# A change to a kernel

A Trainium2 kernel in Tile. Each change is traced through the code before it is run; then its result is given, and at the end why.

## The inputs

From the reference program:

~~~python
D_MODEL = 1024
BATCH = 1
SEQ = 1024
DEPTH = 2
N_A_LAYERS = DEPTH // 2
N_B_LAYERS = DEPTH - N_A_LAYERS
GDN_HEADS = 8
GDN_DK = 128
GDN_DV = 128
GDN_KDIM = GDN_HEADS * GDN_DK
GDN_VDIM = GDN_HEADS * GDN_DV
QKV_DIM = 2 * GDN_KDIM + GDN_VDIM
GDN_PROJ_DIM = QKV_DIM + GDN_VDIM + 2 * GDN_HEADS
CONV_WIDTH = 4
CHUNK = 64
SB_HEADS = 8
SB_DH = D_MODEL // SB_HEADS
SB_DIM = SB_HEADS * SB_DH
Q_BLOCK = 128
D_FF = -(-8 * D_MODEL // (3 * 256)) * 256
EPS = 1e-6
kernel_name = "yoco_gated_deltanet_stick_breaking"
_drawn_inputs = setup_inputs
def setup_inputs(seed: int = 0) -> dict:
    key = jax.random.key(seed)
    ks = jax.random.split(key, 17)
    f32 = jnp.float32
    def dense(k, shape, fan_in, scale=1.0):
        return jax.random.normal(k, shape, f32) * (scale * fan_in ** -0.5)
    def gain(k, shape):
        return 1.0 + 0.02 * jax.random.normal(k, shape, f32)
    out_scale = (2 * DEPTH) ** -0.5
    x = jax.random.normal(ks[0], (BATCH, SEQ, D_MODEL), f32)
    attn_norm = gain(ks[1], (DEPTH, D_MODEL))
    ffn_norm = gain(ks[2], (DEPTH, D_MODEL))
    gdn_w_in = dense(ks[3], (N_A_LAYERS, D_MODEL, GDN_PROJ_DIM), D_MODEL)
    gdn_conv_w = jax.random.normal(ks[4], (N_A_LAYERS, CONV_WIDTH, QKV_DIM), f32) * CONV_WIDTH ** -0.5
    gdn_a_log = jnp.log(jax.random.uniform(ks[5], (N_A_LAYERS, GDN_HEADS), f32, 1.0, 16.0))
    dt = jnp.exp(jax.random.uniform(ks[6], (N_A_LAYERS, GDN_HEADS), f32,
                                    math.log(1e-3), math.log(1e-1)))
    gdn_dt_bias = dt + jnp.log(-jnp.expm1(-dt))
    gdn_o_gain = gain(ks[7], (N_A_LAYERS, GDN_DV))
    gdn_w_out = dense(ks[8], (N_A_LAYERS, GDN_VDIM, D_MODEL), GDN_VDIM, out_scale)
    kv_norm = gain(ks[9], (D_MODEL,))
    w_kv = dense(ks[10], (D_MODEL, 2 * SB_DIM), D_MODEL)
    k_gain = gain(ks[11], (SB_DH,))
    sb_w_q = dense(ks[12], (N_B_LAYERS, D_MODEL, SB_DIM), D_MODEL)
    sb_q_gain = gain(ks[13], (N_B_LAYERS, SB_DH))
    sb_w_out = dense(ks[14], (N_B_LAYERS, SB_DIM, D_MODEL), SB_DIM, out_scale)
    ffn_w_gu = dense(ks[15], (DEPTH, D_MODEL, 2 * D_FF), D_MODEL)
    ffn_w_down = dense(ks[16], (DEPTH, D_FF, D_MODEL), D_FF, out_scale)
    return {"x": x, "attn_norm": attn_norm, "ffn_norm": ffn_norm,
            "gdn_w_in": gdn_w_in, "gdn_conv_w": gdn_conv_w, "gdn_a_log": gdn_a_log,
            "gdn_dt_bias": gdn_dt_bias, "gdn_o_gain": gdn_o_gain, "gdn_w_out": gdn_w_out,
            "kv_norm": kv_norm, "w_kv": w_kv, "k_gain": k_gain,
            "sb_w_q": sb_w_q, "sb_q_gain": sb_q_gain, "sb_w_out": sb_w_out,
            "ffn_w_gu": ffn_w_gu, "ffn_w_down": ffn_w_down}
def setup_inputs(seed=0):
    import zlib
    import numpy as np
    out = dict(_drawn_inputs(seed))
    spreads = {}
    factors = {'attn_norm': 5.203,
     'ffn_norm': 4.965,
     'gdn_o_gain': 8.0,
     'kv_norm': 23.269,
     'k_gain': 22.451,
     'sb_q_gain': 22.782}
    for name, (base, spread) in spreads.items():
        noise = np.random.default_rng([zlib.crc32(name.encode()), seed]).standard_normal(out[name].shape)
        drawn = base * np.exp(spread * noise) if base else spread * noise
        out[name] = __import__('jax').numpy.asarray(drawn.astype(out[name].dtype))
    for name, factor in factors.items():
        out[name] = (out[name] * factor).astype(out[name].dtype)
    return out
~~~

## The kernel

This version passes the check below. Parts that the changes do not touch are left out, as marked.

~~~python
from contextlib import ExitStack
import concourse.bass as bass
import concourse.tile as tile
from concourse import mybir
from concourse.masks import make_identity
from concourse._compat import with_exitstack
F32 = mybir.dt.float32
F32R = mybir.dt.float32r
U8 = mybir.dt.uint8
AF = mybir.ActivationFunctionType
ALU = mybir.AluOpType
AX = mybir.AxisListType
PSUM = bass.MemoryType.PSUM
DRAM = bass.MemoryType.DRAM
P = 128
EPS = 1e-6
@with_exitstack
def yoco_kernel(
    ctx: ExitStack,
    tc: tile.TileContext,
    x: bass.AP,
    attn_norm: bass.AP,
# ... lines 23 to 35 left out
    ffn_w_gu: bass.AP,
    ffn_w_down: bass.AP,
    out: bass.AP,
):
    nc = tc.nc
    act, dve, pool, pe, sp = nc.scalar, nc.vector, nc.gpsimd, nc.tensor, nc.sync
    x2, out2 = x[0], out[0]
    S, D = x2.shape
    NT = S // P
    KT = D // P
    H = gdn_a_log.shape[1]
    CW = gdn_conv_w.shape[1]
    NU = gdn_conv_w.shape[2] // P
    FF = ffn_w_down.shape[1]
    NF = FF // P
    HB = S // 2
    NTH = NT // 2
    DK = P
    def pool_(name, bufs=1, space=None):
        kw = {} if space is None else {"space": space}
        return ctx.enter_context(tc.tile_pool(name=name, bufs=bufs, **kw))
    cpool = pool_("cpool")
# ... lines 58 to 61 left out
    def u_tile():
        return pu.tile([P, HB], F32, tag="u", name="ups")
    def i_tile(shape=(P, 4, P)):
        return pi.tile(list(shape), F32, tag="i", name="ips")
    def n_tile(shape=(P, S)):
        return main.tile(list(shape), F32, tag="n", name="n", bufs=4)
    def x_tile(dt=F32R):
        return main.tile([P, HB], dt, tag="x", name="x", bufs=4 * KT)
    def bc(ap, n=P):
        return ap.unsqueeze(2).broadcast_to([ap.shape[0], ap.shape[1], n])
    ident = cpool.tile([P, P], F32, name="ident")
    make_identity(nc, ident)
    ones = cpool.tile([P, 1], F32, name="ones")
    pool.memset(ones, 1.0)
    mhalf = cpool.tile([P, 4], F32, name="mhalf")
# ... lines 77 to 94 left out
    convc = cpool.tile([P, NR1], F32, name="convc")
    gains = cpool.tile([P, NR2], F32, name="gains")
    dve.tensor_copy(convc, vps[:, 0, :NR1])
    dve.tensor_copy(gains, vps[:, 1, :NR2])
    def gain_cols(i, j, n):
        return gains[:, offs[i] + j * n : offs[i] + (j + 1) * n]
# ... lines 101 to 103 left out
    g_k = gain_cols(4, 0, 1)
    og_half = cpool.tile([P, 1], F32, name="og_half")
    dve.tensor_scalar(og_half, gain_cols(3, 0, 1), 0.5, None, op0=ALU.mult)
    g_q = cpool.tile([P, 1], F32, name="g_q")
    dve.tensor_scalar(g_q, gain_cols(5, 0, 1), float(P) ** -0.5, None, op0=ALU.mult)
    def split(raw, tag, bufs, shape=None, where=None):
        shape = list(raw.shape) if shape is None else shape
        where = main if where is None else where
        hi = where.tile(shape, F32R, tag=tag, name=tag + "h", bufs=bufs)
        lo = where.tile(shape, F32R, tag=tag, name=tag + "l", bufs=bufs)
        act.copy(hi, raw)
        dve.tensor_tensor(lo, raw, hi, op=ALU.subtract)
        return hi, lo
    def raw_tile(shape):
        return main.tile(shape, F32, tag="raw", name="raw", bufs=2)
    def col_unit(w2, c0, gain=None):
        raw = raw_tile([P, KT, P])
        sp.dma_start(raw, w2[:, c0 : c0 + P].rearrange("(kt p) c -> p kt c", p=P))
        if gain is not None:
            pool.tensor_tensor(raw, raw, bc(gain), op=ALU.mult)
        return split(raw, "w", 4)
    def row_unit(w2, r, tag, bufs, where):
        raw = raw_tile([P, D])
        sp.dma_start(raw, w2[r * P : (r + 1) * P, :])
        return split(raw, tag, bufs, where=where)
    def proj_steps(xT, w, take, m=P):
        wh, wl = w
        for hf in range(2):
            o = u_tile()[:m]
            for kt in range(KT):
                xh, xl = xT[hf][kt]
                pe.matmul(o, wh[:, kt, :m], xh, start=kt == 0, stop=False)
                pe.matmul(o, wh[:, kt, :m], xl, start=False, stop=False)
                pe.matmul(o, wl[:, kt, :m], xh, start=False, stop=kt == KT - 1)
                yield 642
            take(hf, slice(hf * HB, (hf + 1) * HB), o)
    class Lookahead:
        def __init__(self, units, load):
            self.todo, self.load, self.ready = list(units), load, []
            self.fill(2)
        def fill(self, n):
            while len(self.ready) < n and self.todo:
                self.ready.append(self.load(self.todo.pop(0)))
        def get(self):
            w = self.ready.pop(0)
            self.fill(1)
            return w
    def run(gen):
        for _ in gen:
            pass
    def proj(*args, **kw):
        run(proj_steps(*args, **kw))
    def merge(*streams):
        streams = [[g, max(total, 1), 0] for g, total in streams]
        while streams:
            st = min(streams, key=lambda v: v[2] / v[1])
            try:
                st[2] += next(st[0])
            except StopIteration:
                streams.remove(st)
    class Norm:
        def __init__(self, gain):
            self.gain, self.xT, self.hn = gain, [], []
        def tile(self, ht):
            n = n_tile()
            ss = main.tile([P, 1], F32, tag="nss", name="nss", bufs=4)
            act.activation(n, ht, AF.Square, accum_out=ss)
            pool.tensor_scalar(ss, ss, 1.0 / D, EPS, op0=ALU.mult, op1=ALU.add)
            pool.tensor_tensor(ss, ss, mhalf[:, 0:1], op=ALU.pow)
            dve.tensor_scalar(n, ht, ss, None, op0=ALU.mult)
            self.hn.append(n)
            if len(self.hn) == NTH:
                self.half()
        def half(self):
            part = []
            for kt in range(KT):
                ps = i_tile()
                for j in range(NTH):
                    pe.transpose(ps[:, j, :], self.hn[j][:, kt * P : (kt + 1) * P], ident)
                xh, xl = x_tile(), x_tile()
                psf = ps.rearrange("p a b -> p (a b)")
                if self.gain is None:
                    act.copy(xh, psf)
                    dve.tensor_tensor(xl, psf, xh, op=ALU.subtract)
                else:
                    g = self.gain[:, kt : kt + 1]
                    act.activation(xh, psf, AF.Copy, scale=g)
                    dve.scalar_tensor_tensor(xl, psf, g, xh, op0=ALU.mult, op1=ALU.subtract)
                part.append((xh, xl))
            self.xT.append(part)
            self.hn = []
# ... lines 195 to 210 left out
    def load_rows(src):
        acc = []
        for t in range(NT):
            acc.append([x_tile(F32) for _ in range(2)])
            for nh in range(2):
                sp.dma_start(acc[t][nh], src[t * P : (t + 1) * P, nh * HB : (nh + 1) * HB])
        return acc
    def out_group(oT, w2, heads, put):
        hid, ws = [], []
        for hd in heads:
            raw = raw_tile([P, S])
            sp.dma_start(raw, oT[hd])
            parts = []
            for hf in range(2):
                src = raw[:, hf * HB : (hf + 1) * HB]
                ah, al = x_tile(), x_tile()
                act.copy(ah, src)
                dve.tensor_tensor(al, src, ah, op=ALU.subtract)
                parts.append((ah, al))
            hid.append(parts)
            ws.append(row_unit(w2, hd, "w", 4, main))
        return down_steps(hid, ws, put)
    def add_into(acc):
        def put(t, nh, ps):
            dve.tensor_tensor(acc[t][nh], acc[t][nh], ps, op=ALU.add)
        return put
    def h_tiles(hp):
        return [hp.tile([P, D], F32, tag="h", name="h", bufs=NT) for _ in range(NT)]
    def final_put(acc, h, done):
        def put(t, nh, ps):
            ns = slice(nh * HB, (nh + 1) * HB)
            dve.tensor_tensor(h[t][:, ns], acc[t][nh] if acc is not None else h[t][:, ns], ps, op=ALU.add)
            if nh == 1:
                done(t, h[t])
        return put
    def ffn(h, xT, w_gu, w_down, hp, done):
        f = 0
        while f < NF:
            n = 3 if (NF - f) % 3 == 0 or NF - f > 4 else 2
            hid = []
            for i in range(f, f + n):
                sg = n_tile()
                parts = []
                def gate(hf, sl, ps):
                    act.activation(sg[:, sl], ps, AF.Silu)
                def up(hf, sl, ps):
                    s = sg[:, sl]
                    dve.tensor_tensor(s, s, ps, op=ALU.mult)
                    ah = hp.tile([P, HB], F32R, tag="hid", name="hidh", bufs=18)
                    al = hp.tile([P, HB], F32R, tag="hid", name="hidl", bufs=18)
                    act.copy(ah, s)
                    dve.tensor_tensor(al, s, ah, op=ALU.subtract)
                    parts.append((ah, al))
# ... lines 264 to 269 left out
    with tc.tile_pool(name="xin", bufs=1) as xp:
        norm = Norm(g_attn[0])
        for t in range(NT):
            ht = xp.tile([P, D], F32, tag="h", name="h", bufs=NT)
            sp.dma_start(ht, x2[t * P : (t + 1) * P, :])
            norm.tile(ht)
        xT = norm.xT
    oT0 = dpool.tile([H, P, S], F32, name="oT0")
    gcd = dpool.tile([H, S], F32, name="gcd")
    with tc.tile_pool(name="gdn", bufs=1) as gp:
        def block_mask(b, lo, hi, cols):
            mf = n_tile((P, P))
            pool.memset(mf, 0.0)
            v = mf.rearrange("p (j r) -> p j r", r=2 * b)[:, :, cols]
            n = v.shape[2]
            pool.memset(v, 1.0)
            pool.affine_select(out=v, in_=v, pattern=[[-2 * b, P // (2 * b)], [0, n]], base=-lo,
                               channel_multiplier=1, compare_op=ALU.is_ge, fill=0.0)
            pool.affine_select(out=v, in_=v, pattern=[[2 * b, P // (2 * b)], [0, n]], base=hi,
                               channel_multiplier=-1, compare_op=ALU.is_ge, fill=0.0)
            return mf
        def low_mask(b):
            m8 = gp.tile([P, P], U8, name=f"mlow{b}")
            dve.tensor_copy(m8, block_mask(b, b, 2 * b - 1, slice(0, b)))
            return m8
        def up_mask(b):
            m8 = gp.tile([P, P], U8, name=f"mup{b}")
            dve.tensor_copy(m8, block_mask(b, 0, b - 1, slice(b, 2 * b)))
            return m8
        BB = 16
        NB = P // BB
        mdiag = gp.tile([P, NB, BB], F32, name="mdiag")
        dve.tensor_copy(mdiag.rearrange("p a b -> p (a b)"), block_mask(BB // 2, 0, BB - 1, slice(0, BB)))
        eye = gp.tile([P, BB], F32, name="eye")
# ... lines 304 to 307 left out
        pool.affine_select(out=e127, in_=e127, pattern=[[0, P]], base=-(P - 1), channel_multiplier=1,
                           compare_op=ALU.is_ge, fill=0.0)
# ... lines 310 to 317 left out
        al8 = gp.tile([64, 2], F32, name="al8")
# ... lines 319 to 326 left out
        rows = n_tile((64, S))
        pool.memset(rows, 0.0)
        sp1 = n_tile((64, S))
        def gates(hf, sl, ps):
            act.activation(rows[0:H, sl], ps[0:H], AF.Tanh, scale=0.5)
            act.activation(sp1[A8, sl], ps[A8], AF.Identity, bias=al8[A8, 1:2])
        proj(xT, ab_w, gates, m=64)
# ... lines 334 to 336 left out
        act.activation(sp2, sp2, AF.Exp, scale=-1.0)
# ... lines 338 to 340 left out
        dve.tensor_tensor_scan(rows[A8], cmask[A8], sp1[A8], 0.0, op0=ALU.mult, op1=ALU.add)
# ... lines 342 to 348 left out
        def col_tile(nm):
            return gp.tile([P, NT, H], F32, name=nm)
# ... lines 351 to 361 left out
        def conv_take(u):
            xr = n_tile((P, S + CW - 1))
            y = gp.tile([P, S], F32, tag="y", name="y", bufs=7)
            w = [convc[:, j * NU + u : j * NU + u + 1] for j in range(CW)]
            def take(hf, sl, ps):
                if hf == 0:
                    pool.memset(xr[:, 0 : CW - 1], 0.0)
                act.copy(xr[:, CW - 1 + sl.start : CW - 1 + sl.stop], ps)
                ys = y[:, sl]
                dve.tensor_scalar(ys, xr[:, sl], w[0], None, op0=ALU.mult)
                for j in range(1, CW):
                    dve.scalar_tensor_tensor(ys, xr[:, j + sl.start : j + sl.stop], w[j], ys, op0=ALU.mult, op1=ALU.add)
                th = half("tmp", 3).rearrange("p a b -> p (a b)")
                act.activation(th, ys, AF.Tanh, scale=0.5)
                dve.scalar_tensor_tensor(ys, th, 1.0, ys, op0=ALU.add, op1=ALU.mult)
            return y, take
        def z_take():
            sz = [half("sz", 3).rearrange("p a b -> p (a b)") for _ in range(2)]
            def take(hf, sl, ps):
                act.activation(sz[hf], ps, AF.Tanh, scale=0.5)
                dve.scalar_tensor_tensor(sz[hf], sz[hf], 1.0, ps, op0=ALU.add, op1=ALU.mult)
            return sz, take
        def half(tag, bufs=2):
            return gp.tile([P, 4, P], F32, tag=tag, name=tag, bufs=bufs)
        def small(tag, bufs=4):
            return gp.tile([P, 4], F32, tag=tag, name=tag, bufs=bufs)
        def transpose4(src):
            ps = i_tile()
            for j in range(4):
                pe.transpose(ps[:, j, :], src(j), ident)
            return ps
        def mm4(lhs, rhs):
            ps = i_tile()
            for j in range(4):
                pe.matmul(ps[:, j, :], lhs[:, j, :], rhs[:, j, :], start=True, stop=True)
            return ps
        def mbc(m):
            return m.unsqueeze(1).broadcast_to([P, 4, P])
        ys, st = {}, {}
        def prep_steps(hd, hf):
            yk, yv, yq = (ys[hd, n] for n in "kvq")
            cs = slice(4 * hf, 4 * hf + 4)
            fs = slice(hf * HB, (hf + 1) * HB)
            def hv(t):
                return t[:, fs].rearrange("p (a b) -> p a b", b=P)
            k4, v4, q4 = hv(yk), hv(yv), hv(yq)
            gb = half("gb", 2)
            sp.dma_start(gb.rearrange("p a b -> p (a b)"), gcd[hd, fs].partition_broadcast(P))
            df = half("tmp", 3)
            dve.tensor_tensor(df, gb, bc(gcc[:, cs, hd]), op=ALU.subtract)
            a = half("a")
            pool.affine_select(out=a, in_=df, pattern=[[0, 4], [-1, P]], base=-1, channel_multiplier=1,
                               compare_op=ALU.is_ge, fill=30000.0)
            act.activation(a, a, AF.Exp, scale=-1.0)
            et = half("et")
            pool.affine_select(out=et, in_=df, pattern=[[0, 4], [1, P]], base=0, channel_multiplier=-1,
                               compare_op=ALU.is_ge, fill=-30000.0)
            act.activation(et, et, AF.Exp)
            act.activation(gb, gb, AF.Exp)
            yield 1
            kps = transpose4(lambda j: k4[:, j, :])
            sq = half("tmp", 3)
            act.activation(sq, kps, AF.Square)
            kd = half("kd")
            dve.tensor_tensor(kd, kps, bc(ekd[:, cs, hd]), op=ALU.mult)
            rk, r2, bp, bg = small("rk"), small("r2"), small("bp"), small("bg")
            dve.tensor_reduce(rk, sq, axis=AX.X, op=ALU.add)
            dve.tensor_scalar(rk, rk, 4.0 * EPS, None, op0=ALU.add)
            dve.reciprocal(r2, rk)
            dve.tensor_tensor(bp, r2, nb[:, cs, hd], op=ALU.mult)
            dve.tensor_tensor(bg, r2, nbeg[:, cs, hd], op=ALU.mult)
            pool.tensor_tensor(rk, rk, mhalf, op=ALU.pow)
            pool.tensor_tensor(rk, rk, hb[:, cs, hd], op=ALU.mult)
            yield 436
            gps = mm4(k4, k4)
            for j in range(4):
                dve.scalar_tensor_tensor(a[:, j, :], gps[:, j, :], bp[:, j : j + 1], a[:, j, :],
                                         op0=ALU.mult, op1=ALU.mult)
            yield 872
            am = half("tmp", 3)
            pool.tensor_tensor(am.rearrange("p a (b j) -> p a b j", j=BB), a.rearrange("p a (b j) -> p a b j", j=BB),
                               mdiag.unsqueeze(1).broadcast_to([P, 4, NB, BB]), op=ALU.mult)
            ad = gp.tile([P, 4, BB], F32, tag="ad", name="ad", bufs=2)
            dve.tensor_reduce(ad, am.rearrange("p a (b j) -> p a j b", j=BB), axis=AX.X, op=ALU.add)
            adv = dpool.tile([P, 4 * BB], F32, tag="adr", name="adr", bufs=2)
            sp.dma_start(adv, ad.rearrange("p a b -> p (a b)"))
            ab = gp.tile([P, BB, 4, BB], F32, tag="ab", name="ab", bufs=2)
            abf = ab.rearrange("p s c j -> p (s c j)")
            for b in range(NB):
                src = adv[b * BB : (b + 1) * BB, :].rearrange("s x -> (s x)")
                sp.dma_start(abf[b * BB : (b + 1) * BB, :], src.partition_broadcast(BB))
            aps = transpose4(lambda j: a[:, j, :])
            at = half("at")
            act.copy(at, aps)
            yield 436
            vps_ = transpose4(lambda j: v4[:, j, :])
            vb = half("vb")
            dve.tensor_tensor(vb, vps_, bc(rk), op=ALU.mult)
            yield 436
            kqps = mm4(k4, q4)
            dve.tensor_tensor(et, kqps, et, op=ALU.mult)
            yield 872
            qd = half("qd")
            pool.tensor_tensor(qd, q4, gb, op=ALU.mult)
            sq2 = half("tmp", 3)
            act.activation(sq2, q4, AF.Square)
            qps = i_tile((P, 4))
            for j in range(4):
                pe.matmul(qps[:, j : j + 1], sq2[:, j, :], ones, start=True, stop=True)
            qe = small("qe")
            dve.tensor_scalar(qe, qps, EPS * DK, 4.0 * EPS * EPS * DK, op0=ALU.mult, op1=ALU.add)
            yield 872
            t16 = gp.tile([P, 4, BB], F32, tag="tc", name="tc", bufs=2)
            pool.tensor_copy(t16, eye.unsqueeze(1).broadcast_to([P, 4, BB]))
            pr = gp.tile([P, 4, BB], F32, tag="pr", name="pr", bufs=2)
            for s_ in range(BB - 1, 0, -1):
                pool.tensor_tensor(pr[:, :, :s_], ab[:, s_, :, :s_], t16[:, :, s_ : s_ + 1].broadcast_to([P, 4, s_]),
                                   op=ALU.mult)
                pool.tensor_tensor(t16[:, :, :s_], t16[:, :, :s_], pr[:, :, :s_], op=ALU.add)
            tm = half("tm", 1)
            pool.tensor_tensor(tm.rearrange("p a (b j) -> p a b j", j=BB), t16.unsqueeze(2).broadcast_to([P, 4, NB, BB]),
                               mdiag.unsqueeze(1).broadcast_to([P, 4, NB, BB]), op=ALU.mult)
            st[hd, hf] = (k4, at, kd, vb, qd, et, bg, qe, tm)
            yield 1
        state = [None]
        def scan_steps(hd, hf):
            k4, at, kd, vb, qd, et, bg, qe, tm = st.pop((hd, hf))
            um = half("um")
            umf, tmf = um.rearrange("p a b -> p (a b)"), tm.rearrange("p a b -> p (a b)")
            dve.transpose(umf, tmf)
# ... lines 492 to 521 left out
            for j in range(4):
# ... lines 523 to 525 left out
                else:
                    rps = i_tile((P, P))
                    pe.matmul(rps, k4[:, j, :], state[0], start=True, stop=True)
                    r = gp.tile([P, P], F32, tag="r", name="r", bufs=2)
# ... lines 530 to 532 left out
                vnps = i_tile((P, P))
                pe.matmul(vnps, um[:, j, :], r, start=True, stop=True)
                vn = gp.tile([P, P], F32, tag="vn", name="vn", bufs=2)
                dve.tensor_copy(vn, vnps)
                yield 218
                if c < NT - 1:
                    sps = i_tile((P, P))
                    pe.matmul(sps, kd[:, j, :], vn, start=True, stop=True)
                    ns = gp.tile([P, P], F32, tag="st", name="st", bufs=2)
                    if state[0] is None:
                        dve.tensor_copy(ns, sps)
                    else:
                        dve.scalar_tensor_tensor(ns, state[0], egl[:, c, hd : hd + 1], sps, op0=ALU.mult, op1=ALU.add)
                pe.matmul(ops[:, j, :], et[:, j, :], vn, start=state[0] is None, stop=True)
                if c < NT - 1:
                    state[0] = ns
                yield 436
            ot = half("ot", 1)
            act.copy(ot, ops)
            sq3 = half("tmp", 3)
            act.activation(sq3, ops, AF.Square)
            ro = small("ro")
            dve.tensor_reduce(ro, sq3, axis=AX.X, op=ALU.add)
            dve.scalar_tensor_tensor(ro, ro, 1.0 / P, qe, op0=ALU.mult, op1=ALU.add)
            pool.tensor_tensor(ro, ro, mhalf, op=ALU.pow)
            dve.tensor_tensor(ot, ot, bc(ro), op=ALU.mult)
            yield 1
            otps = transpose4(lambda j: ot[:, j, :])
            og = half("og", 1)
            ogf = og.rearrange("p a b -> p (a b)")
            dve.scalar_tensor_tensor(ogf, otps.rearrange("p a b -> p (a b)"), og_half, ys[hd, "z"][hf],
                                     op0=ALU.mult, op1=ALU.mult)
            sp.dma_start(oT0[hd, :, hf * HB : (hf + 1) * HB], ogf)
            yield 436
        first = {"q": 0, "k": H, "v": 2 * H, "z": 3 * H}
        units = [(hd, n) for hd in range(H) for n in "kvqz"]
        la = Lookahead(units, lambda u: col_unit(wi, (first[u[1]] + u[0]) * P))
        def unit_steps(n):
            for _ in range(n):
                if not units:
                    return
                hd, nm = units[0]
                units.pop(0)
                w = la.get()
                ys[hd, nm], take = z_take() if nm == "z" else conv_take(first[nm] + hd)
                yield from proj_steps(xT, w, take)
        PREP, SCAN, UNIT = 3900, 9000, 10300
        run(unit_steps(3))
        merge((prep_steps(0, 0), PREP), (unit_steps(2), 2 * UNIT))
        items = [(hd, hf) for hd in range(H) for hf in range(2)]
        groups = [(0, 1), (2, 3), (4, 5), (6, 7)]
        acc = None
        for k, it in enumerate(items):
            streams = [(scan_steps(*it), SCAN)]
            if k + 1 < len(items):
                streams.append((prep_steps(*items[k + 1]), PREP))
            if units:
                streams.append((unit_steps(2), 2 * UNIT))
            else:
                acc = load_rows(x2) if acc is None else acc
                streams.append((out_group(oT0, gdn_w_out[0], groups.pop(0), add_into(acc)), 2 * UNIT))
            merge(*streams)
    def mixer_tail(groups, oT, w2, acc, hp, done):
        h = h_tiles(hp)
        for g in groups[:-1]:
            run(out_group(oT, w2, g, add_into(acc)))
        run(out_group(oT, w2, groups[-1], final_put(acc, h, done)))
        return h
    hsp = dpool.tile([S, D], F32, name="hsp")
    with tc.tile_pool(name="ffn0", bufs=1) as hp:
        norm = Norm(g_ffn[0])
        h = mixer_tail(groups, oT0, gdn_w_out[0], acc, hp, lambda t, ht: norm.tile(ht))
        norm1 = Norm(None)
        def spill(t, ht):
            sp.dma_start(hsp[t * P : (t + 1) * P, :], ht)
            norm1.tile(ht)
        ffn(h, norm.xT, ffn_w_gu[0], ffn_w_down[0], hp, spill)
        xT = norm1.xT
    oT1 = dpool.tile([H, P, S], F32, name="oT1")
    with tc.tile_pool(name="sba", bufs=1) as ap_:
        tc.keep_in_program_order(act.preload_act_table_set("natural_log_exp_and_others"))
        def sb_tile(tag, nm):
            return ap_.tile([P, S], F32R, tag=tag, name=nm, bufs=4 if tag != "v" else 3)
        def head_q(hd):
            hi, lo = sb_tile("q", "qh"), sb_tile("q", "ql")
            ss = ap_.tile([P, NT], F32, tag="ssq", name="ssq", bufs=2)
            def take(hf, sl, ps):
                act.activation(hi[:, sl], ps, AF.Copy, scale=g_q)
                dve.scalar_tensor_tensor(lo[:, sl], ps, g_q, hi[:, sl], op0=ALU.mult, op1=ALU.subtract)
                sq = ap_.tile([P, 4, P], F32, tag="sq", name="sq", bufs=2)
                act.activation(sq.rearrange("p a b -> p (a b)"), ps, AF.Square)
                sps = i_tile((P, 4))
                for j in range(4):
                    pe.matmul(sps[:, j : j + 1], sq[:, j, :], ones, start=True, stop=True)
                s_ = ss[:, 4 * hf : 4 * hf + 4]
                dve.tensor_scalar(s_, sps, 1.0 / P, EPS, op0=ALU.mult, op1=ALU.add)
                pool.tensor_tensor(s_, s_, mhalf, op=ALU.pow)
            qkv[hd, "q"] = (hi, lo, ss)
            yield from proj_steps(xT, la1.get(), take)
        def head_rows(hd, gain, tag):
            f = n_tile()
            hi, lo = sb_tile(tag, tag + "h"), sb_tile(tag, tag + "l")
            qkv[hd, tag] = (hi, lo)
            yield from proj_steps(xT, la1.get(), lambda hf, sl, ps: act.copy(f[:, sl], ps))
            for hf in range(2):
                hs = slice(hf * HB, (hf + 1) * HB)
                tps = i_tile()
                for j in range(4):
                    pe.transpose(tps[:, j, :], f[:, hf * HB + j * P : hf * HB + (j + 1) * P], ident)
                tpf = tps.rearrange("p a b -> p (a b)")
                if gain is None:
                    act.copy(hi[:, hs], tpf)
                    dve.tensor_tensor(lo[:, hs], tpf, hi[:, hs], op=ALU.subtract)
                    yield 436
                    continue
                sq = ap_.tile([P, 4, P], F32, tag="sq", name="sq", bufs=2)
                act.activation(sq, tps, AF.Square)
                ss = ap_.tile([P, 4], F32, tag="ss", name="ss", bufs=4)
                dve.tensor_reduce(ss, sq, axis=AX.X, op=ALU.add)
                pool.tensor_scalar(ss, ss, 1.0 / P, EPS, op0=ALU.mult, op1=ALU.add)
                pool.tensor_tensor(ss, ss, mhalf, op=ALU.pow)
                dve.tensor_tensor(sq, tps, bc(ss), op=ALU.mult)
                yield 436
                t2 = i_tile()
                for j in range(4):
                    pe.transpose(t2[:, j, :], sq[:, j, :], ident)
                t2f = t2.rearrange("p a b -> p (a b)")
                act.activation(hi[:, hs], t2f, AF.Copy, scale=gain)
                dve.scalar_tensor_tensor(lo[:, hs], t2f, gain, hi[:, hs], op0=ALU.mult, op1=ALU.subtract)
                yield 436
        def z_tile(tag):
            return ap_.tile([P, S], F32, tag=tag, name=tag, bufs=3)
        qkv, zs, ats, ofs = {}, {}, {}, {}
        def sb_weights(hd, tb):
            (qh, ql, qs), (kh, kl) = qkv[hd, "q"], qkv[hd, "k"]
            w = (tb + 1) * P
            ts_ = slice(tb * P, (tb + 1) * P)
            z = z_tile("z")
            for s0 in range(0, w, 512):
                n = min(512, w - s0)
                ss_ = slice(s0, s0 + n)
                zps = i_tile((P, 512))
                pe.matmul(zps[:, :n], qh[:, ts_], kh[:, ss_], start=True, stop=False)
                pe.matmul(zps[:, :n], qh[:, ts_], kl[:, ss_], start=False, stop=False)
                pe.matmul(zps[:, :n], ql[:, ts_], kh[:, ss_], start=False, stop=True)
                act.activation(z[:, ss_], zps[:, :n], AF.Copy, scale=qs[:, tb : tb + 1])
                yield 3 * max(107, n * 0.417)
            zd = z[:, ts_]
            pool.affine_select(out=zd, in_=zd, pattern=[[-1, P]], base=-1, channel_multiplier=1,
                               compare_op=ALU.is_ge, fill=-1e30)
            l = z_tile("l")
            act.activation(l[:, :w], z[:, :w], AF.Abs)
            act.activation(l[:, :w], l[:, :w], AF.Exp, scale=-1.0)
            act.activation(l[:, :w], l[:, :w], AF.Ln, bias=1.0)
            dve.scalar_tensor_tensor(l[:, :w], z[:, :w], 0.0, l[:, :w], op0=ALU.max, op1=ALU.add)
            rv = l[:, :w][:, ::-1]
            dve.tensor_tensor_scan(rv, rv, rv, 0.0, op0=ALU.add, op1=ALU.bypass)
            dve.tensor_tensor(z[:, :w], z[:, :w], l[:, :w], op=ALU.subtract)
            act.activation(z[:, :w], z[:, :w], AF.Exp)
            zs[hd, tb] = z
        def sb_transpose(hd, tb):
            pr, b = divmod(tb, 2)
            if b == 0:
                ats[hd, pr] = [ap_.tile([P, NT, 2 * P], F32R, tag="att", name="att" + n, bufs=3) for n in "hl"]
            ath, atl = ats[hd, pr]
            z = zs.pop((hd, tb))
            for j0 in range(0, tb + 1, 4):
                n = min(4, tb + 1 - j0)
                tps = i_tile()
                for j in range(n):
                    pe.transpose(tps[:, j, :], z[:, (j0 + j) * P : (j0 + j + 1) * P], ident)
                o = (slice(None), slice(j0, j0 + n), slice(b * P, (b + 1) * P))
                act.copy(ath[o], tps[:, :n, :])
                dve.tensor_tensor(atl[o], tps[:, :n, :], ath[o], op=ALU.subtract)
                yield 109 * n
        def sb_values(hd, pr):
            vh, vl = qkv[hd, "v"]
            ath, atl = ats.pop((hd, pr))
            if pr == 0:
                ofs[hd] = n_tile()
            of = ofs[hd]
            nj = 2 * pr + 2
            ops = i_tile((P, 2 * P))
            for j in range(nj):
                js = slice(j * P, (j + 1) * P)
                cs = slice(0, 2 * P) if j < nj - 1 else slice(P, 2 * P)
                pe.matmul(ops[:, cs], vh[:, js], ath[:, j, cs], start=j == 0, stop=False)
                pe.matmul(ops[:, cs], vh[:, js], atl[:, j, cs], start=False, stop=False)
                pe.matmul(ops[:, cs], vl[:, js], ath[:, j, cs], start=False, stop=j == nj - 1)
                yield 321
            act.copy(of[:, 2 * pr * P : (2 * pr + 2) * P], ops)
            if pr == NT // 2 - 1:
                sp.dma_start(oT1[hd], of)
        def sb_order():
            LAG = 2
            blocks = [(hd, tb) for hd in range(H) for tb in range(NT)]
            for k in range(len(blocks) + LAG):
                if k < len(blocks):
                    yield blocks[k], sb_weights(*blocks[k])
                if k >= LAG:
                    hd, tb = blocks[k - LAG]
                    yield blocks[min(k, len(blocks) - 1)], sb_transpose(hd, tb)
                    if tb % 2:
                        yield blocks[min(k, len(blocks) - 1)], sb_values(hd, tb // 2)
        order = list(sb_order())
        def sb_steps(hd):
            while order and order[0][0][0] == hd:
                yield from order.pop(0)[1]
        src = {"q": (sb_w_q[0], 0, g_attn[1]), "k": (w_kv, 0, g_kv), "v": (w_kv, H, g_kv)}
        units = [(hd, n) for hd in range(H) for n in "kqv"]
        la1 = Lookahead(units, lambda u: col_unit(src[u[1]][0], (src[u[1]][1] + u[0]) * P, src[u[1]][2]))
        def qkv_steps(hd):
            yield from head_rows(hd, g_k, "k")
            yield from head_q(hd)
            yield from head_rows(hd, None, "v")
        ATT, QKV = 20000, 35000
        run(qkv_steps(0))
        groups = [(0, 1), (2, 3), (4, 5), (6, 7)]
        for hd in range(H):
            if hd + 1 < H:
                merge((sb_steps(hd), ATT), (qkv_steps(hd + 1), QKV))
            else:
                acc = load_rows(hsp)
                def tail():
                    for g in groups[:2]:
                        yield from out_group(oT1, sb_w_out[0], g, add_into(acc))
                merge((sb_steps(hd), ATT), (tail(), 4 * UNIT))
        groups = groups[2:]
    with tc.tile_pool(name="ffn1", bufs=1) as hp:
        norm = Norm(g_ffn[1])
        h = mixer_tail(groups, oT1, sb_w_out[0], acc, hp, lambda t, ht: norm.tile(ht))
        ffn(h, norm.xT, ffn_w_gu[1], ffn_w_down[1], hp,
            lambda t, ht: sp.dma_start(out2[t * P : (t + 1) * P, :], ht))
_INS = ['x', 'attn_norm', 'ffn_norm', 'gdn_w_in', 'gdn_conv_w', 'gdn_a_log', 'gdn_dt_bias', 'gdn_o_gain',
        'gdn_w_out', 'kv_norm', 'w_kv', 'k_gain', 'sb_w_q', 'sb_q_gain', 'sb_w_out', 'ffn_w_gu', 'ffn_w_down']
_OUTS = [((1, 1024, 1024), 'float32')]
def kernel(**inputs):
    import numpy as _np
    import concourse.bacc as _bacc
    import concourse.tile as _tile
    from concourse import mybir as _mybir
    from concourse.bass_utils import run_bass_kernel_spmd as _run
    nc = _bacc.Bacc("TRN2", target_bir_lowering=False, num_devices=1)
    arrays, args = {}, []
    for name in _INS:
        a = _np.ascontiguousarray(inputs[name])
        arrays[f"in_{name}_dram"] = a
        args.append(nc.dram_tensor(f"in_{name}_dram", a.shape, _mybir.dt.from_np(a.dtype), kind="ExternalInput").ap())
    for i, (shape, dtype) in enumerate(_OUTS):
        dt = _mybir.dt.from_np(_np.dtype(dtype))
        args.append(nc.dram_tensor(f"out_{i}_dram", shape, dt, kind="ExternalOutput").ap())
# ... lines 784 to 789 left out
~~~

## The check

Each version is built for the chip and then run in the instruction-level simulator with its race detector on. The run must end, and the outputs must be finite and agree with the reference within bounds. A version can fail by a data race, a semaphore race, a deadlock, NaN or inf, wrong values, a read of memory that it has not written, or a refusal by the build. The simulator fills memory that was never written with NaN and refuses most reads of bytes that still belong to an earlier tile. Tile gives a tile its slot at its first write; tiles of one tag take their slots in the order in which the code first writes them, while other ready work may be reordered; a deadlock over slots is found when the kernel is built. The race detector takes semaphore waits and drains, with what follows from them, as order. Queue order serves between TensorE's matmuls and transposes, except in the row-tile case below; on another engine it does not order a compute instruction's write after an earlier compute instruction's read, whatever the distance. It also counts as data races, when nothing orders them, two engines on one PSUM bank and 32-partition quadrant, reads included; two matmuls from different row tiles of one tiling mode into one bank and quadrant; and two Pool instructions in which different Q7 cores both read or both write the same 16 partitions, the cores being counted from each operand's start partition. A wait on an engine's compute instruction covers its earlier compute instructions. Most reads of SBUF or PSUM bytes last written under another tensor's name are refused, padding included.

## Change 1, to the kernel above

~~~diff
--- before.py
+++ after.py
@@ -36,6 +36,7 @@
     ffn_w_gu: bass.AP,
     ffn_w_down: bass.AP,
     out: bass.AP,
+    stop: int = 99,
 ):
     nc = tc.nc
     act, dve, pool, pe, sp = nc.scalar, nc.vector, nc.gpsimd, nc.tensor, nc.sync
@@ -390,6 +391,10 @@
             for j in range(4):
                 pe.transpose(ps[:, j, :], src(j), ident)
             return ps
+        def row_squares(out_, ps):
+            for j in range(4):
+                junk = gp.tile([P, P], F32, tag="junk", name="junk", bufs=2)
+                act.activation(junk, ps[:, j, :], AF.Square, accum_out=out_[:, j : j + 1])
         def mm4(lhs, rhs):
             ps = i_tile()
             for j in range(4):
@@ -420,12 +425,10 @@
             act.activation(gb, gb, AF.Exp)
             yield 1
             kps = transpose4(lambda j: k4[:, j, :])
-            sq = half("tmp", 3)
-            act.activation(sq, kps, AF.Square)
             kd = half("kd")
             dve.tensor_tensor(kd, kps, bc(ekd[:, cs, hd]), op=ALU.mult)
             rk, r2, bp, bg = small("rk"), small("r2"), small("bp"), small("bg")
-            dve.tensor_reduce(rk, sq, axis=AX.X, op=ALU.add)
+            row_squares(rk, kps)
             dve.tensor_scalar(rk, rk, 4.0 * EPS, None, op0=ALU.add)
             dve.reciprocal(r2, rk)
             dve.tensor_tensor(bp, r2, nb[:, cs, hd], op=ALU.mult)
@@ -433,6 +436,7 @@
             pool.tensor_tensor(rk, rk, mhalf, op=ALU.pow)
             pool.tensor_tensor(rk, rk, hb[:, cs, hd], op=ALU.mult)
             yield 436
+            yield gated_out()
             gps = mm4(k4, k4)
             for j in range(4):
                 dve.scalar_tensor_tensor(a[:, j, :], gps[:, j, :], bp[:, j : j + 1], a[:, j, :],
@@ -463,14 +467,11 @@
             yield 872
             qd = half("qd")
             pool.tensor_tensor(qd, q4, gb, op=ALU.mult)
-            sq2 = half("tmp", 3)
-            act.activation(sq2, q4, AF.Square)
-            qps = i_tile((P, 4))
-            for j in range(4):
-                pe.matmul(qps[:, j : j + 1], sq2[:, j, :], ones, start=True, stop=True)
+            qps = transpose4(lambda j: q4[:, j, :])
             qe = small("qe")
-            dve.tensor_scalar(qe, qps, EPS * DK, 4.0 * EPS * EPS * DK, op0=ALU.mult, op1=ALU.add)
-            yield 872
+            row_squares(qe, qps)
+            dve.tensor_scalar(qe, qe, EPS * DK, 4.0 * EPS * EPS * DK, op0=ALU.mult, op1=ALU.add)
+            yield 436
             t16 = gp.tile([P, 4, BB], F32, tag="tc", name="tc", bufs=2)
             pool.tensor_copy(t16, eye.unsqueeze(1).broadcast_to([P, 4, BB]))
             pr = gp.tile([P, 4, BB], F32, tag="pr", name="pr", bufs=2)
@@ -549,21 +550,25 @@
                 yield 436
             ot = half("ot", 1)
             act.copy(ot, ops)
-            sq3 = half("tmp", 3)
-            act.activation(sq3, ops, AF.Square)
             ro = small("ro")
-            dve.tensor_reduce(ro, sq3, axis=AX.X, op=ALU.add)
+            row_squares(ro, ops)
             dve.scalar_tensor_tensor(ro, ro, 1.0 / P, qe, op0=ALU.mult, op1=ALU.add)
             pool.tensor_tensor(ro, ro, mhalf, op=ALU.pow)
             dve.tensor_tensor(ot, ot, bc(ro), op=ALU.mult)
+            pend.append((hd, hf, ot))
             yield 1
+        pend = []
+        def gated_out():
+            if not pend:
+                return 0
+            hd, hf, ot = pend.pop(0)
             otps = transpose4(lambda j: ot[:, j, :])
             og = half("og", 1)
             ogf = og.rearrange("p a b -> p (a b)")
             dve.scalar_tensor_tensor(ogf, otps.rearrange("p a b -> p (a b)"), og_half, ys[hd, "z"][hf],
                                      op0=ALU.mult, op1=ALU.mult)
             sp.dma_start(oT0[hd, :, hf * HB : (hf + 1) * HB], ogf)
-            yield 436
+            return 436
         first = {"q": 0, "k": H, "v": 2 * H, "z": 3 * H}
         units = [(hd, n) for hd in range(H) for n in "kvqz"]
         la = Lookahead(units, lambda u: col_unit(wi, (first[u[1]] + u[0]) * P))
@@ -592,6 +597,7 @@
                 acc = load_rows(x2) if acc is None else acc
                 streams.append((out_group(oT0, gdn_w_out[0], groups.pop(0), add_into(acc)), 2 * UNIT))
             merge(*streams)
+        gated_out()
     def mixer_tail(groups, oT, w2, acc, hp, done):
         h = h_tiles(hp)
         for g in groups[:-1]:
@@ -613,61 +619,90 @@
         tc.keep_in_program_order(act.preload_act_table_set("natural_log_exp_and_others"))
         def sb_tile(tag, nm):
             return ap_.tile([P, S], F32R, tag=tag, name=nm, bufs=4 if tag != "v" else 3)
+        posts, clock = [], [0]
+        def post(delay, fn, *args):
+            posts.append((clock[0] + delay, fn, args))
+        def with_posts(gen):
+            for cost in gen:
+                clock[0] += cost
+                yield cost
+                while posts and posts[0][0] <= clock[0]:
+                    _, fn, args = posts.pop(0)
+                    yield fn(*args)
+        def flush():
+            while posts:
+                _, fn, args = posts.pop(0)
+                fn(*args)
+        def transpose_half(f, hf):
+            tps = i_tile()
+            for j in range(4):
+                pe.transpose(tps[:, j, :], f[:, hf * HB + j * P : hf * HB + (j + 1) * P], ident)
+            return tps
+        def row_norm(s_, tps):
+            sq = ap_.tile([P, 4, P], F32, tag="sq", name="sq", bufs=2)
+            act.activation(sq, tps, AF.Square)
+            dve.tensor_reduce(s_, sq, axis=AX.X, op=ALU.add)
+            pool.tensor_scalar(s_, s_, 1.0 / P, EPS, op0=ALU.mult, op1=ALU.add)
+            pool.tensor_tensor(s_, s_, mhalf, op=ALU.pow)
         def head_q(hd):
             hi, lo = sb_tile("q", "qh"), sb_tile("q", "ql")
             ss = ap_.tile([P, NT], F32, tag="ssq", name="ssq", bufs=2)
+            f = n_tile()
+            def norm(hf):
+                row_norm(ss[:, 4 * hf : 4 * hf + 4], transpose_half(f, hf))
+                return 436
             def take(hf, sl, ps):
+                act.copy(f[:, sl], ps)
                 act.activation(hi[:, sl], ps, AF.Copy, scale=g_q)
                 dve.scalar_tensor_tensor(lo[:, sl], ps, g_q, hi[:, sl], op0=ALU.mult, op1=ALU.subtract)
-                sq = ap_.tile([P, 4, P], F32, tag="sq", name="sq", bufs=2)
-                act.activation(sq.rearrange("p a b -> p (a b)"), ps, AF.Square)
-                sps = i_tile((P, 4))
-                for j in range(4):
-                    pe.matmul(sps[:, j : j + 1], sq[:, j, :], ones, start=True, stop=True)
-                s_ = ss[:, 4 * hf : 4 * hf + 4]
-                dve.tensor_scalar(s_, sps, 1.0 / P, EPS, op0=ALU.mult, op1=ALU.add)
-                pool.tensor_tensor(s_, s_, mhalf, op=ALU.pow)
+                post(3000, norm, hf)
             qkv[hd, "q"] = (hi, lo, ss)
             yield from proj_steps(xT, la1.get(), take)
-        def head_rows(hd, gain, tag):
+        def head_k(hd):
             f = n_tile()
-            hi, lo = sb_tile(tag, tag + "h"), sb_tile(tag, tag + "l")
-            qkv[hd, tag] = (hi, lo)
-            yield from proj_steps(xT, la1.get(), lambda hf, sl, ps: act.copy(f[:, sl], ps))
-            for hf in range(2):
+            hi, lo = sb_tile("k", "kh"), sb_tile("k", "kl")
+            qkv[hd, "k"] = (hi, lo)
+            def norm(hf):
+                tps = transpose_half(f, hf)
+                ss = ap_.tile([P, 4], F32, tag="ss", name="ss", bufs=4)
+                row_norm(ss, tps)
+                fs = f[:, hf * HB : (hf + 1) * HB].rearrange("p (a b) -> p a b", b=P)
+                dve.tensor_tensor(fs, tps, bc(ss), op=ALU.mult)
+                post(3500, back, hf)
+                return 436
+            def back(hf):
                 hs = slice(hf * HB, (hf + 1) * HB)
-                tps = i_tile()
-                for j in range(4):
-                    pe.transpose(tps[:, j, :], f[:, hf * HB + j * P : hf * HB + (j + 1) * P], ident)
-                tpf = tps.rearrange("p a b -> p (a b)")
-                if gain is None:
-                    act.copy(hi[:, hs], tpf)
-                    dve.tensor_tensor(lo[:, hs], tpf, hi[:, hs], op=ALU.subtract)
-                    yield 436
-                    continue
-                sq = ap_.tile([P, 4, P], F32, tag="sq", name="sq", bufs=2)
-                act.activation(sq, tps, AF.Square)
-                ss = ap_.tile([P, 4], F32, tag="ss", name="ss", bufs=4)
-                dve.tensor_reduce(ss, sq, axis=AX.X, op=ALU.add)
-                pool.tensor_scalar(ss, ss, 1.0 / P, EPS, op0=ALU.mult, op1=ALU.add)
-                pool.tensor_tensor(ss, ss, mhalf, op=ALU.pow)
-                dve.tensor_tensor(sq, tps, bc(ss), op=ALU.mult)
-                yield 436
-                t2 = i_tile()
-                for j in range(4):
-                    pe.transpose(t2[:, j, :], sq[:, j, :], ident)
-                t2f = t2.rearrange("p a b -> p (a b)")
-                act.activation(hi[:, hs], t2f, AF.Copy, scale=gain)
-                dve.scalar_tensor_tensor(lo[:, hs], t2f, gain, hi[:, hs], op0=ALU.mult, op1=ALU.subtract)
-                yield 436
+                tf = transpose_half(f, hf).rearrange("p a b -> p (a b)")
+                act.activation(hi[:, hs], tf, AF.Copy, scale=g_k)
+                dve.scalar_tensor_tensor(lo[:, hs], tf, g_k, hi[:, hs], op0=ALU.mult, op1=ALU.subtract)
+                return 436
+            def take(hf, sl, ps):
+                act.copy(f[:, sl], ps)
+                post(3000, norm, hf)
+            yield from proj_steps(xT, la1.get(), take)
+        def head_v(hd):
+            f = n_tile()
+            hi, lo = sb_tile("v", "vh"), sb_tile("v", "vl")
+            qkv[hd, "v"] = (hi, lo)
+            def rows(hf):
+                hs = slice(hf * HB, (hf + 1) * HB)
+                tf = transpose_half(f, hf).rearrange("p a b -> p (a b)")
+                act.copy(hi[:, hs], tf)
+                dve.tensor_tensor(lo[:, hs], tf, hi[:, hs], op=ALU.subtract)
+                return 436
+            def take(hf, sl, ps):
+                act.copy(f[:, sl], ps)
+                post(3000, rows, hf)
+            yield from proj_steps(xT, la1.get(), take)
         def z_tile(tag):
-            return ap_.tile([P, S], F32, tag=tag, name=tag, bufs=3)
+            return ap_.tile([P, S], F32, tag=tag, name=tag, bufs=3 if tag == "z" else 2)
         qkv, zs, ats, ofs = {}, {}, {}, {}
         def sb_weights(hd, tb):
             (qh, ql, qs), (kh, kl) = qkv[hd, "q"], qkv[hd, "k"]
             w = (tb + 1) * P
             ts_ = slice(tb * P, (tb + 1) * P)
-            z = z_tile("z")
+            z, l = z_tile("z"), z_tile("l")
+            sc = qs[:, tb : tb + 1]
             for s0 in range(0, w, 512):
                 n = min(512, w - s0)
                 ss_ = slice(s0, s0 + n)
@@ -675,16 +710,17 @@
                 pe.matmul(zps[:, :n], qh[:, ts_], kh[:, ss_], start=True, stop=False)
                 pe.matmul(zps[:, :n], qh[:, ts_], kl[:, ss_], start=False, stop=False)
                 pe.matmul(zps[:, :n], ql[:, ts_], kh[:, ss_], start=False, stop=True)
-                act.activation(z[:, ss_], zps[:, :n], AF.Copy, scale=qs[:, tb : tb + 1])
+                act.activation(l[:, ss_], zps[:, :n], AF.Abs, scale=sc)
+                dve.tensor_scalar(z[:, ss_], zps[:, :n], sc, None, op0=ALU.mult)
                 yield 3 * max(107, n * 0.417)
             zd = z[:, ts_]
             pool.affine_select(out=zd, in_=zd, pattern=[[-1, P]], base=-1, channel_multiplier=1,
                                compare_op=ALU.is_ge, fill=-1e30)
-            l = z_tile("l")
-            act.activation(l[:, :w], z[:, :w], AF.Abs)
             act.activation(l[:, :w], l[:, :w], AF.Exp, scale=-1.0)
             act.activation(l[:, :w], l[:, :w], AF.Ln, bias=1.0)
             dve.scalar_tensor_tensor(l[:, :w], z[:, :w], 0.0, l[:, :w], op0=ALU.max, op1=ALU.add)
+            pool.affine_select(out=l[:, ts_], in_=l[:, ts_], pattern=[[-1, P]], base=-1, channel_multiplier=1,
+                               compare_op=ALU.is_ge, fill=0.0)
             rv = l[:, :w][:, ::-1]
             dve.tensor_tensor_scan(rv, rv, rv, 0.0, op0=ALU.add, op1=ALU.bypass)
             dve.tensor_tensor(z[:, :w], z[:, :w], l[:, :w], op=ALU.subtract)
@@ -693,7 +729,7 @@
         def sb_transpose(hd, tb):
             pr, b = divmod(tb, 2)
             if b == 0:
-                ats[hd, pr] = [ap_.tile([P, NT, 2 * P], F32R, tag="att", name="att" + n, bufs=3) for n in "hl"]
+                ats[hd, pr] = [ap_.tile([P, NT, 2 * P], F32R, tag="att", name="att" + n, bufs=4) for n in "hl"]
             ath, atl = ats[hd, pr]
             z = zs.pop((hd, tb))
             for j0 in range(0, tb + 1, 4):
@@ -724,34 +760,39 @@
             if pr == NT // 2 - 1:
                 sp.dma_start(oT1[hd], of)
         def sb_order():
-            LAG = 2
             blocks = [(hd, tb) for hd in range(H) for tb in range(NT)]
-            for k in range(len(blocks) + LAG):
-                if k < len(blocks):
-                    yield blocks[k], sb_weights(*blocks[k])
-                if k >= LAG:
-                    hd, tb = blocks[k - LAG]
-                    yield blocks[min(k, len(blocks) - 1)], sb_transpose(hd, tb)
-                    if tb % 2:
-                        yield blocks[min(k, len(blocks) - 1)], sb_values(hd, tb // 2)
+            n = len(blocks)
+            for k in range(n + 3):
+                at_ = blocks[min(k, n - 1)][0]
+                if k < n:
+                    yield at_, sb_weights(*blocks[k])
+                if 2 <= k < n + 2:
+                    yield at_, sb_transpose(*blocks[k - 2])
+                if k >= 3 and blocks[k - 3][1] % 2:
+                    hd, tb = blocks[k - 3]
+                    yield at_, sb_values(hd, tb // 2)
         order = list(sb_order())
         def sb_steps(hd):
-            while order and order[0][0][0] == hd:
+            while order and order[0][0] == hd:
                 yield from order.pop(0)[1]
         src = {"q": (sb_w_q[0], 0, g_attn[1]), "k": (w_kv, 0, g_kv), "v": (w_kv, H, g_kv)}
         units = [(hd, n) for hd in range(H) for n in "kqv"]
         la1 = Lookahead(units, lambda u: col_unit(src[u[1]][0], (src[u[1]][1] + u[0]) * P, src[u[1]][2]))
         def qkv_steps(hd):
-            yield from head_rows(hd, g_k, "k")
+            yield from with_posts(head_all(hd))
+        def head_all(hd):
+            yield from head_k(hd)
             yield from head_q(hd)
-            yield from head_rows(hd, None, "v")
+            yield from head_v(hd)
         ATT, QKV = 20000, 35000
         run(qkv_steps(0))
+        flush()
         groups = [(0, 1), (2, 3), (4, 5), (6, 7)]
         for hd in range(H):
             if hd + 1 < H:
                 merge((sb_steps(hd), ATT), (qkv_steps(hd + 1), QKV))
             else:
+                flush()
                 acc = load_rows(hsp)
                 def tail():
                     for g in groups[:2]:
~~~

### Trace

1. The diff, in order.
 - `stop: int = 99`: a parameter that no printed line reads.
 - `row_squares`: new tag "junk" (2 × 512 B in `gp`). Four ScalarE Square passes over a PSUM bank, with accumulators into columns of a [P,4] tile.
 - `prep_steps`: the k norm uses `row_squares(rk, kps)`. `yield gated_out()` is added. The q norm uses four transposes in place of matmuls with `ones`.
 - `scan_steps`: `row_squares(ro, ops)`, then `pend.append((hd, hf, ot))`. The transpose, gating and store move into `gated_out`, called in `prep_steps` and once after the items loop.
 - Attention: `posts`/`clock`, with `head_k`, `head_q` and `head_v` issuing transposes later. q takes an "n" tile.
 - `sb_weights`: `l` and `z` both come from `zps`, with a second mask on `l`. Tag "l" goes from 3 to 2 buffers, "att" from 3 to 4.
 - `sb_order`: values lag three blocks. `flush()` is added twice.

2. Is `row_squares` legal and complete? ScalarE may read PSUM, and `out_[:, j : j + 1]` is written for j = 0..3, so all four columns of `rk`, `qe` and `ro` exist before the DVE reads. The accumulator overwrites rather than needing a seed: `Norm.tile` gives `accum_out=ss` a fresh tile and its result is used directly. "junk" is only written, and two slots alternate under Tile's dependencies. `kps` is read by DVE (`kd`) and ScalarE. The Trainium skill's PSUM page says two engines on one bank and quadrant collide, reads included; Tile serializes same-bank pairs of two engines within a tensor. This closes.

3. Is the q norm the same number? The old `qps[:, j]` summed squares of `q4[:, j, :]` over partitions (channels), one value per token. The transpose puts tokens on partitions, and the Square sums over the 128 channels in the free dimension. The later `dve.tensor_scalar(qe, qe, ...)` keeps both constants. Equal.

4. How many items enter `pend`, and how many leave? There are 16 items, k = 0..15. `scan_steps(*items[k])` runs in merge k and appends once at its end. `prep_steps(*items[k + 1])` runs in the same merge and calls `gated_out` once, near its start.
 - Preparatory merge: prep 0 calls it, `if not pend: return 0`.
 - Merge 0: prep 1 reaches the call after costs 1 + 436, a share of 437/3900 = 0.11. The scan's printed yields for its four chunks alone are 4 × (218 + 436) = 2616, or 0.29 of 9000, so it has not appended. The call returns 0. Scan 0 then appends item 0.
 - Merge 1: prep 2 pops item 0. Scan 1 appends item 1.
 - Merge 7: prep 8 pops item 6; scan 7 appends item 7.
 - Merge 14: prep 15 pops item 13; scan 14 appends item 14.
 - Merge 15: `if k + 1 < len(items)` is false, so there is no prep and no pop. Scan 15 appends item 15, and `pend` holds items 14 and 15.
 - After the loop: one `gated_out()` runs `pend.pop(0)`, which is item 14, (7, 0).
 Sixteen appends meet fifteen pops. Item 15, (7, 1), stays in `pend`.

5. Could another line store item 15? Part of `scan_steps` is left out, but the diff removes its only visible store there and changes no unseen line. The store to `oT0` is `sp.dma_start(oT0[hd, :, hf * HB : (hf + 1) * HB], ogf)`, now inside `gated_out`, whose calls are all in the diff. So `oT0[7, :, 512:1024]` is never written.

6. Who reads those bytes? Units: 32, with 3 + 2 taken first and 27 left; merges 0..13 consume them. Merge 14 takes group (0, 1) and merge 15 takes (2, 3). `mixer_tail` then runs (4, 5) and (6, 7). `out_group` does `sp.dma_start(raw, oT[hd])` for hd = 7, all 1024 columns. `oT0` is the first `dpool` tile printed, so its bytes hold the simulator's NaN. `act.copy(ah, src)` for hf = 1 would take NaN into the hidden operand and on into `down_steps` (left out); `final_put` would add the result into `h`, if the load passes those bytes. The unwritten half is read on every schedule.

7. Does the single "ot" slot jam first? Item 15's `act.copy(ot, ops)` needs the slot of item 14, whose last readers, the transposes in the final `gated_out`, come later in the code. Those need only a PSUM slot, and other ready work may be reordered, so the copy waits and then proceeds. Earlier items are read in the following merge before the next `ot`. The number of `pi` buffers is left out, but nothing printed makes a cycle.
 For "sz" (3 slots), the second half of z for head 1 comes in merge 1 and needs the slot of z (0, 0), read by prep 2 in merge 1. No cycle there.

8. Do the posts all run before their readers? Each projection half costs 8 × 642 = 5136. k takes at 5136 and 10272; norm 0 fires at 8346 and posts its back at 11846; norm 1 fires at 13482 and posts its back at 16982. q's norms are due at 18408 and 23544, v's at 28680 and 33816. The list stays in due order. Only v's second half is left at 30816. For heads 0 and 7 `flush()` runs it; otherwise it fires about five yields into the next merge, while `sb_values(hd, 2)`, its first reader, comes at k = 8hd + 8, one head later. Closed.

9. Slots in attention: `z` of block k is freed at k + 2, after three are live, and "z" has 3. "l" lives within one block. For "att", pair pr is first written at k = 2pr + 2, and pair pr − 2 is consumed at 2pr, so two pairs fit four buffers. "v" keeps 3: the low half of head hd + 1 waits for `sb_values(hd, 3)`, which does not depend on it.

10. Masks: `z` is filled with −1e30 before the max, and the masked part of `l` is then set to 0.0, matching the old ln(1 + 0) + 0. Finite and equal.

11. Space in the attention phase: "att" adds 8192 B and "l" gives back 4096, a growth of 4096 B.
 - `main`: n 4 × 4108 = 16432 before padding, x 65536, w 16384, raw 8192: 106544.
 - `sba`: q 16384, k 16384, v 12288, z 12288, l 8192, att 32768, sq 4096: 102400.
 - Total 208944 of about 208 KiB, leaving about 3,900 B for `cpool` and small tiles. The printed ones take about 1.2 KiB before padding; other lines are left out. A refusal is possible, not shown.

12. Weighing. The unpopped item 15 is certain on every schedule, while the space question is only open. The bytes are never-written DRAM, which this simulator fills with NaN; bytes belonging to an earlier tile are not involved. The forecast is NaN from `oT0[7]`'s second half spreading through the mixer output, with a report as an unwritten read the nearest alternative.

Verdict before the run: it produces NaN or inf (chance of passing: 3 in 100).

### Result

The version produced NaN or inf.

~~~text
NonfiniteError: oT0_310 has 65536 nan elements, 50%
~~~

## Trying a fix

Steps 4 to 6 found it: `oT0_310` is `oT0`, and 65536 = 128 × 512, 50% of the [128, 1024] block `oT[7]`, is item 15's unstored half. The single `gated_out()` after the loop stores item 14; a repair must empty `pend` there.

~~~diff
--- before.py
+++ after.py
@@ -598,5 +598,6 @@
                 streams.append((out_group(oT0, gdn_w_out[0], groups.pop(0), add_into(acc)), 2 * UNIT))
             merge(*streams)
-        gated_out()
+        while pend:
+            gated_out()
     def mixer_tail(groups, oT, w2, acc, hp, done):
         h = h_tiles(hp)
~~~

Two pops after the loop make sixteen stores for sixteen items, before `mixer_tail` loads head 7. The build already accepted item 15's `ot` waiting on item 14's transposes; the second pop adds one PSUM tile and one `og`, whose slot frees after the first store. It adds no SBUF tag. The remaining risk is the later attention phase, which the NaN may have hidden: the posted norms, the second mask and the new slot counts. Those closed in the trace. Chance of passing: 88 in 100.

The patched version passed the check.

The run confirms that draining `pend` after the loop stores the missing half; the patched version was not run on a chip. The patch cures the fault and gives up no part of the change. "a repair must empty `pend` there" is too strong: one more `gated_out()` inside the items loop, when `k + 1 < len(items)` is false and `prep_steps` is absent, would pop item 14, and the final call item 15.

## Why change 1 failed

The rule comes from the code: every tuple that `pend.append((hd, hf, ot))` adds must be popped by a `gated_out` call, since the only visible store to `oT0` now sits there. Before the change each `scan_steps` stored its own `og` before it ended, so no item depended on a later one.

A chip would be harmed too (not run): the code leaves half of head 7 unstored, so the output projection would read whatever lay in that DRAM.

The trace in hindsight. Step 4 decided it with its count of appends and pops, and steps 5 and 6 located the bytes and their reader; these hold. The pass of the patched version settles for the simulator and the build the doubts on the single "ot" slot (step 7), the post times (step 8), the slots for attention (step 9) and the space total (step 11), since it keeps those lines. Steps 5, 6 and 7 leaned on left-out lines: the rest of `scan_steps`, `down_steps` and the `pi` buffers. The message names `oT0` itself, so the run does not show the spread that steps 6 and 12 describe. Step 2 took the accumulator's overwrite from the use in `Norm.tile`; the values that passed bear it out in the simulator. The runs showed no second fault.

To carry over. When a change defers a stage's store to a list that a later iteration pops, count appends against pops through the first and last iterations, including those in which the popping stream does not exist, and check that the final drain empties the list.
